# A change to a kernel

A Trainium2 kernel in raw Bass. Each change is traced through the code before it is run; then its result is given, and at the end why.

## The inputs

From the reference program:

~~~python
D_MODEL = 1024
BATCH = 1
SEQ = 256
DEPTH = 2
N_GMLP_GROUPS = 8
GMLP_GROUP_DIM = 64
GMLP_WIDTH = N_GMLP_GROUPS * GMLP_GROUP_DIM
CHUNK = 128
N_SB_HEADS = 8
SB_HEAD_DIM = 64
SB_WIDTH = N_SB_HEADS * SB_HEAD_DIM
SB_BLOCK = 128
EVEN_IN_WIDTH = 2 * GMLP_WIDTH + 3 * SB_WIDTH
EVEN_MIX_WIDTH = GMLP_WIDTH + SB_WIDTH
CONV_WIDTH = D_MODEL
CONV_K = 3
N_GROUPS = 4
EXPERTS_PER_GROUP = 8
N_EXPERTS = N_GROUPS * EXPERTS_PER_GROUP
EXPERT_TOP_K = 2
EXPERT_FF = 512
EPS = 1e-6
N_EVEN = (DEPTH + 1) // 2
N_ODD = DEPTH // 2
kernel_name = "hybrid_gmlp_stickbreak_shortconv_hmoe"
_drawn_inputs = setup_inputs
def setup_inputs(seed: int = 0) -> dict:
    key = jax.random.key(seed)
    ks = jax.random.split(key, 18)
    f32 = jnp.float32
    nrm = lambda k, shape, scale: jax.random.normal(k, shape, f32) * scale
    return {
        "x": jax.random.normal(ks[0], (BATCH, SEQ, D_MODEL), f32),
        "even_w_in": nrm(ks[1], (N_EVEN, D_MODEL, EVEN_IN_WIDTH), D_MODEL ** -0.5),
        "even_w_out": nrm(ks[2], (N_EVEN, EVEN_MIX_WIDTH, D_MODEL), EVEN_MIX_WIDTH ** -0.5),
        "gmlp_w_s": nrm(ks[3], (N_EVEN, N_GMLP_GROUPS, CHUNK, CHUNK), CHUNK ** -0.5),
        "gmlp_b_s": 1.0 + nrm(ks[4], (N_EVEN, N_GMLP_GROUPS, CHUNK), 0.1),
        "gmlp_v_gain": 1.0 + nrm(ks[5], (N_EVEN, N_GMLP_GROUPS, GMLP_GROUP_DIM), 0.05),
        "odd_w_in": nrm(ks[6], (N_ODD, D_MODEL, 3 * CONV_WIDTH), D_MODEL ** -0.5),
        "odd_conv_w": nrm(ks[7], (N_ODD, CONV_K, CONV_WIDTH), CONV_K ** -0.5),
        "odd_w_out": nrm(ks[8], (N_ODD, CONV_WIDTH, D_MODEL), CONV_WIDTH ** -0.5),
        "norm_mix": 1.0 + nrm(ks[9], (DEPTH, D_MODEL), 0.05),
        "norm_ffn": 1.0 + nrm(ks[10], (DEPTH, D_MODEL), 0.05),
        "router_group": nrm(ks[11], (DEPTH, D_MODEL, N_GROUPS), D_MODEL ** -0.5),
        "router_expert": nrm(ks[12], (DEPTH, N_GROUPS, D_MODEL, EXPERTS_PER_GROUP), D_MODEL ** -0.5),
        "w_gate": nrm(ks[13], (DEPTH, N_EXPERTS, D_MODEL, EXPERT_FF), D_MODEL ** -0.5),
        "w_up": nrm(ks[14], (DEPTH, N_EXPERTS, D_MODEL, EXPERT_FF), D_MODEL ** -0.5),
        "w_down": nrm(ks[15], (DEPTH, N_EXPERTS, EXPERT_FF, D_MODEL), EXPERT_FF ** -0.5),
        "norm_final": 1.0 + nrm(ks[16], (D_MODEL,), 0.05),
    }
def setup_inputs(seed=0):
    import zlib
    import numpy as np
    out = dict(_drawn_inputs(seed))
    spreads = {}
    factors = {}
    for name, (base, spread) in spreads.items():
        noise = np.random.default_rng([zlib.crc32(name.encode()), seed]).standard_normal(out[name].shape)
        drawn = base * np.exp(spread * noise) if base else spread * noise
        out[name] = __import__('jax').numpy.asarray(drawn.astype(out[name].dtype))
    for name, factor in factors.items():
        out[name] = (out[name] * factor).astype(out[name].dtype)
    return out
~~~

## The kernel

This version passes the check below. Parts that the changes do not touch are left out, as marked.

~~~python
from contextlib import ExitStack, contextmanager
import concourse.bass as bass
from concourse import mybir
F32 = mybir.dt.float32
F32R = mybir.dt.float32r
BF16 = mybir.dt.bfloat16
I32 = mybir.dt.int32
ALU = mybir.AluOpType
ACT = mybir.ActivationFunctionType
AX_X = mybir.AxisListType.X
P = 128
D = 1024
S = 256
TT = S // P
# ... lines 15 to 20 left out
NE = G * EG
FF = 512
CAP = 32
NP = P // CAP
FP = FF // NP
DP = D // NP
# ... lines 27 to 89 left out
def trunk(nc, x_in, even_first, even_second, even_w_in, even_w_out, gmlp_w_s, gmlp_b_s, columns,
          odd_first, odd_w_in, odd_w_out, norm_gains, router, expert_weights_in, last_down, norm_final, out):
    with ExitStack() as ctx:
# ... lines 93 to 96 left out
        def sb_halves(name, cols, pieces=1):
            with ExitStack() as first:
                halves = [first.enter_context(nc.sbuf_tensor(f"{name}_halves{i}", [P, cols // pieces], F32R))
# ... lines 100 to 150 left out
        cmb = temp(TT * P)
        yy = temp(DP)
# ... lines 153 to 199 left out
        quarter_landed = [sem(f"quarter_landed{j}") for j in range(NP)]
# ... lines 201 to 235 left out
        gate_ready = sem("gate_ready")
        o_ready = sem("o_ready")
        pc_ready, pc_taken = sem("pc_ready"), sem("pc_taken")
        ph_ready, y_made = sem("ph_ready"), sem("y_made")
        pb_ready = sem("pb_ready")
        logits_ready, tops_ready, exps_ready = sem("logits_ready"), sem("tops_ready"), sem("exps_ready")
        chosen_ready, rank_ready, extra_ready = sem("chosen_ready"), sem("rank_ready"), sem("extra_ready")
        counts_ready = sem("counts_ready")
        sel_ready, gathered = sem("sel_ready"), sem("gathered")
        xg_turned, xg_ready = sem("xg_turned"), sem("xg_ready")
        wsel_ready, cmb_turned, cmb_ready = sem("wsel_ready"), sem("cmb_turned"), sem("cmb_ready")
        gu_ready, silu_ready, h_ready = sem("gu_ready"), sem("silu_ready"), sem("h_ready")
        hhT_ready, y_ready, yy_ready = sem("hhT_ready"), sem("y_ready"), sem("yy_ready")
        xs = [{n: sem(f"x{n}{l}") for n in (
            "landed", "gate", "sel", "gathered", "raw", "xg", "gu", "silu", "h", "hhT", "turned", "evac", "y", "yy", "done")}
            for l in range(2)]
        block = ctx.enter_context(nc.Block())
        def slot(n):
            return ring[:, place(n) * SLOT:(place(n) + 1) * SLOT]
        def wide(n):
            return slot(n).rearrange("p (k f) -> p k f", k=K)
        def tall(n):
            return slot(n).rearrange("p (j d) -> p j d", j=4)
        def lo_slot(n):
            return spare_halves[:, :] if n == L_EVEN else slot_halves[place(n)][:, :]
        def hi_slot(n):
            return slot_halves[place(n - LAG)][:, :]
        def raw_part(n, part):
            ks = pieces(n)[part]
            if n == L_EVEN:
                return w_raw[:, ks.start, :]
            return slot(n)[:, 512 * ks.start:512 * ks.stop]
        def used_up(n):
            if n == HOLE:
                return used_up(L_ODD + 1)
            for l in range(2):
                if L_MOE[l] <= n < L_MOE[l] + PER_MOE:
                    n -= L_MOE[l]
                    if n >= 3 * EARLY:
                        n += 3
                    e, mat = divmod(n, 3)
                    return (gate_used, gu_ready, y_ready)[mat], after(l, e)
            if n < L_MOE[0]:
                return ((q_ready, 2), (k_ready, 2), (vv_ready, 2), (v_ready, 2), (u_ready, 2),
                        (out_half, 1), (o_ready, TT))[n - L_EVEN]
            return ((pc_ready, 2), (ph_ready, 2), (pb_ready, 2), (pc_ready, 4), (ph_ready, 4), (pb_ready, 4),
                    (out_half, 2), (o_ready, 2 * TT + 1))[n - L_ODD]
        def is_split(n):
            return n in SPLIT
        def wait_landed(eng, n):
            eng.wait_ge(landed[place(n)], 16 * single_count(n))
        @contextmanager
        def further(eng):
            total = eng.value_load(extra[0:1, 2 * NE:2 * NE + 1], min_val=0, max_val=MAX_TOTAL)
            @contextmanager
            def each():
                with eng.Fori(0, NE) as e:
                    blocks = eng.value_load(extra[0:1, bass.ds(e, 1)], min_val=0, max_val=MAX_MORE)
                    before = eng.value_load(extra[0:1, bass.ds(e + NE, 1)], min_val=0, max_val=MAX_TOTAL)
                    with eng.If(blocks > 0):
                        with eng.Fori(0, blocks) as r:
                            yield e, r, before + r + 1
                    eng.nop()
            each.total = total
            with eng.If(total > 0):
                yield each
            eng.nop()
# ... lines 303 to 309 stand in the diff
                sp.dma_start(dst, src).then_inc(landed[place(n)], 16)
            def fill(n, src, dst):
                former = n - RING
                if is_split(former + LAG):
                    former += LAG
                if former >= 0:
                    sp.wait_ge(*used_up(former))
                load(n, src, dst)
            def piece_of(flat, ks, width):
                run = flat[P * width * ks.start:P * width * ks.stop]
                return run.rearrange("(p k f) -> p k f", p=P, f=width)
            def load_piece(n, src, part, landed_of):
                ks = pieces(n)[part]
                sp.dma_start(wide(n)[:, ks.start:ks.stop, :], piece_of(src, ks, 512)).then_inc(landed_of[part], 16)
            def load_early(l, i, part, parts):
                w = matrix(l, EARLY, i)
                n = HK // parts
                for half in range(2):
                    k = HK * half + n * part
                    sp.dma_start(early[l][i][half].rearrange("p (k f) -> p k f", k=HK)[:, n * part:n * (part + 1), :],
                                 w[:, k:k + n, :]).then_inc(early_landed[i], 16)
            def load_spare(l):
                sp.wait_ge(*((y_ready, after(l - 1, EARLY)) if l else used_up(L_EVEN)))
                sp.dma_start(spare, matrix(l, EARLY, 2)).then_inc(spare_landed, 16)
            def matrix(l, e, mat):
                w = expert_weights_in[l, e][:, SLOT * mat:SLOT * (mat + 1)]
                return w.rearrange("p (j d) -> p j d", j=4) if mat == 2 else w.rearrange("p (k f) -> p k f", k=K)
            def buffer(n, mat):
                return tall(n) if mat == 2 else wide(n)
            def first(l, i, mat):
                n = entry(l, RING_FIRST[i]) + mat
                fill(n, matrix(l, RING_FIRST[i], mat), buffer(n, mat))
            def second(l, e):
                for mat in range(3):
                    n = entry(l, e) + mat
                    fill(n, matrix(l, e, mat), buffer(n, mat))
            def whole(l, e, i, former):
                at = third(l, (i - 1) % TRI)
                sp.wait_ge(gu_ready, after(l, former))
                sp.dma_start(ring[:, SLOT * 3 * at:SLOT * (3 * at + 2)],
                             expert_weights_in[l, e][:, 0:2 * SLOT]).then_inc(pair_landed[at], 16)
                sp.wait_ge(y_ready, after(l, former))
                sp.dma_start(ring[:, SLOT * (3 * at + 2):SLOT * (3 * at + 3)],
                             expert_weights_in[l, e][:, 2 * SLOT:3 * SLOT]).then_inc(landed[3 * at + 2], 16)
            def turns(l, start, stop):
                with sp.Fori(start, stop) as b:
                    for i in range(TRI):
                        whole(l, b * TRI + i, i, b * TRI + (i - TRI))
            def overflow(l):
                X = xs[l]
                sp.wait_ge(extra_ready, l + 1)
                with further(sp) as each:
                    with each() as (e, r, n):
                        for mat in range(3):
                            sp.wait_ge(X[("done", "gate", "gu")[mat]], n)
                            src = matrix(l, e, mat)
                            if mat < 2:
                                dst = xb.rearrange("p (k f) -> p k f", k=K)
                            else:
                                dst = xb.rearrange("p (j d) -> p j d", j=4)
                            sp.dma_start(dst, src).then_inc(X["landed"], 16)
            def experts(l):
                if l:
                    first(l, 2, 2)
                    load_spare(l)
                first(l, 0, 0)
                first(l, 0, 1)
                if l == 0:
                    load_spare(l)
                first(l, 0, 2)
                first(l, 1, 0)
                if l == 0:
                    first(l, 1, 1)
                sp.wait_ge(*((even_lo, 6), (pb_ready, 4))[l])
                load_early(l, 0, 0, 1)
                first(l, 1, 2 - l)
                first(l, 2, 1 - l)
                load_early(l, 1, 0, 2)
                first(l, 1 + (l == 0), 2 * l)
                first(l, 2, 2 - l)
# ... lines 390 to 406 left out
                for j in range(NP):
# ... lines 408 to 476 left out
        def _(act):
# ... lines 478 to 641 left out
            def expert(l, e):
# ... lines 643 to 645 left out
                act.activation(cmb, BB[:, 0:S], ACT.Copy).then_inc(cmb_ready, 1)
                act.wait_ge(y_ready, after(l, e))
                act.activation(yy, YB[:, 0:DP], ACT.Copy).then_inc(yy_ready, 1)
            def last_experts(l):
                for e in LAST_TWO:
                    act.wait_ge(gu_ready, after(l, e))
                    act.activation(sg, GU[:, 0:FP], ACT.Silu).then_inc(silu_ready, 1)
                    if e == LAST_TWO[1]:
                        act.wait_ge(y_ready, after(l, LAST_TWO[0]))
                        act.activation(yy, YB[:, 0:DP], ACT.Copy).then_inc(yy_ready, 1)
                    act.wait_ge(cmb_turned, after(l, e))
                    act.activation(cmb, BB[:, 0:S], ACT.Copy).then_inc(cmb_ready, 1)
# ... lines 658 to 673 left out
            def more_experts(l):
                X = xs[l]
                act.wait_ge(extra_ready, l + 1)
                with further(act) as each:
                    with each() as (e, r, n):
# ... lines 679 to 681 left out
                        act.activation(cmb, BB[:, 0:S], ACT.Copy).then_inc(X["evac"], 1)
                        act.wait_ge(X["y"], n)
                        act.activation(yy, YB[:, 0:DP], ACT.Copy).then_inc(X["yy"], 1)
# ... lines 685 to 712 left out
        def _(dve):
# ... lines 714 to 989 left out
                link(dve.tensor_tensor(over, counts.unsqueeze(2).to_broadcast([P, NE, MAX_MORE]),
                                       limits.unsqueeze(1).to_broadcast([P, NE, MAX_MORE]), ALU.is_gt))
            def more_blocks(l):
                link(dve.tensor_reduce(more, over, AX_X, ALU.add))
                for buf in sums:
                    link(dve.memset(buf, 0.0))
                link(dve.tensor_copy(sums[0][:, HALO:], more))
                step, n = 1, 0
                while step < NE:
                    src, dst = sums[n % 2], sums[(n + 1) % 2]
                    link(dve.tensor_tensor(dst[:, HALO:], src[:, HALO:], src[:, HALO - step:HALO - step + NE], ALU.add))
                    step, n = 2 * step, n + 1
                total = sums[n % 2]
                link(dve.tensor_copy(extra[:, 0:NE], more))
                link(dve.tensor_tensor(extra[:, NE:2 * NE], total[:, HALO:], more, ALU.subtract))
                link(dve.tensor_copy(extra[:, 2 * NE:], total[:, HALO + NE - 1:]))
                dve.sem_inc(extra_ready, 1)
            def at(e, t):
                return (e + t * (NE + 1))
            def turn_h(to=hhT):
                return dve.transpose(to.rearrange("p (j c) -> p j c", j=NP), hh.rearrange("p (q j) -> p j q", j=NP))
            def choose(i, ranks, e):
                for t in range(TT):
                    last = dve.tensor_scalar(sel[:, t, CAP * i:CAP * (i + 1)], ranks, pos[:, bass.ds(at(e, t), 1)],
                                             rstd[:, t:t + 1], ALU.is_equal, ALU.mult)
                return last
            def turn_gathered(i):
                return dve.transpose(xg[:, i, :, :], XB[:, 0:DP].rearrange("p (q k) -> p k q", k=K))
            def gain_gathered(l, i):
                return dve.tensor_tensor(xg[:, i, :, :], xg[:, i, :, :],
                                         gains[:, 2 * l + 1, :].unsqueeze(2).to_broadcast([P, K, CAP]), ALU.mult)
            def weigh(l, e):
                for t in range(TT):
                    c = at(e, t)
                    last = dve.tensor_scalar(wsel[:, t, :].rearrange("p (n c) -> p n c", n=NP),
                                             count[:, 1:CAP + 1].unsqueeze(1).to_broadcast([P, NP, CAP]),
                                             pos[:, bass.ds(c, 1)], cw[:, bass.ds(c, 1)], ALU.is_equal, ALU.mult)
                return last
            def gather(l, e, i):
                dve.wait_ge(gathered, after(l, e))
                turn_gathered(i).then_inc(xg_turned, 1)
                dve.wait_ge(xg_turned, after(l, e))
                gain_gathered(l, i).then_inc(xg_ready, 1)
            def expert(l, T, i, last=False):
                e = T * TRI + i
                if not last:
                    choose((i + 1) % TRI, count[:, 1:CAP + 1], e + 1).then_inc(sel_ready, 1)
                dve.wait_ge(gu_ready, after(l, e))
                dve.wait_ge(silu_ready, after(l, e))
                dve.tensor_tensor(hh, GU[:, FP:2 * FP], sg, ALU.mult).then_inc(h_ready, 1)
                dve.wait_ge(h_ready, after(l, e))
                turn_h(last_hhT if last else hhT).then_inc(hhT_ready, 1)
                if last:
                    dve.wait_ge(y_ready, after(l, e))
                    dve.tensor_copy(yy, YB[:, 0:DP]).then_inc(yy_ready, 1)
                else:
                    gather(l, e + 1, (i + 1) % TRI)
                    dve.wait_ge(cmb_turned, after(l, e))
                    weigh(l, e + 1).then_inc(wsel_ready, 1)
            def moe(l):
                update(l)
                for t in range(TT):
                    copy_turned(l, t)
                invert(l, 1)
                fillers()
                route(l)
                choose(0, count[:, 1:CAP + 1], 0).then_inc(sel_ready, 1)
                gather(l, 0, 0)
# ... lines 1058 to 1065 stand in the diff
                        for i in range(TRI):
                            expert(l, b, i)
                    if start == 0:
                        more_experts(l)
                for e in range(TURNS * TRI, NE):
                    expert(l, e // TRI, e % TRI, last=e == NE - 1)
            def more_experts(l):
                X = xs[l]
                with further(dve) as each:
                    dve.wait_ge(wsel_ready, after(l, PAUSE + 1))
                    with each() as (e, r, n):
                        dve.wait_ge(X["done"], n)
                        ranks = count[:, bass.ds((r + 1) * CAP + 1, CAP)]
                        choose(SPARE_XG, ranks, e)
                        for t in range(TT):
                            c = at(e, t)
                            last = dve.tensor_scalar(wsel[:, t, :].rearrange("p (n c) -> p n c", n=NP),
                                                     ranks.unsqueeze(1).to_broadcast([P, NP, CAP]),
                                                     pos[:, bass.ds(c, 1)], cw[:, bass.ds(c, 1)], ALU.is_equal, ALU.mult)
                        last.then_inc(X["sel"], 1)
                        dve.wait_ge(X["gathered"], n)
                        turn_gathered(SPARE_XG).then_inc(X["raw"], 1)
                        dve.wait_ge(X["raw"], n)
                        gain_gathered(l, SPARE_XG).then_inc(X["xg"], 1)
                        dve.wait_ge(X["gu"], n)
                        dve.wait_ge(X["silu"], n)
                        dve.tensor_tensor(hh, GU[:, FP:2 * FP], sg, ALU.mult).then_inc(X["h"], 1)
                        dve.wait_ge(X["h"], n)
                        turn_h().then_inc(X["hhT"], 1)
                    dve.wait_ge(X["done"], each.total + 1)
                    weigh(l, PAUSE + 1).then_inc(X["sel"], 1)
                    dve.memset(yy, 0.0).then_inc(X["sel"], 1)
            norm_even(0)
            even()
            moe(0)
            norm_even(2)
            odd()
            moe(1)
            dve.wait_ge(o_ready, 2 * (TT + 1))
            wait_landed(dve, L_GAIN)
            gain = slot(L_GAIN)[:, 0:D].rearrange("p (c d) -> p c d", c=NP)
            for h in (1, 0):
                if h == 0:
                    dve.wait_ge(squared, 1)
                for t in range(TT):
                    last = dve.tensor_tensor(fin[:, t, :].rearrange("p (c d) -> p c d", c=NP)[:, 2 * h:2 * h + 2, :],
                                             psum[:, 2 * h:2 * h + 2, DP * t:DP * (t + 1)], gain[:, 2 * h:2 * h + 2, :], ALU.mult)
                last.then_inc(gained, 1)
            dve.wait_ge(squared, 2)
            dve.tensor_tensor(ssq[:, :], half_ssq[:, 0:2], half_ssq[:, 2:4], ALU.add).then_inc(ssq_ready, 1)
            dve.wait_ge(std_ready, 2 * TT + 1)
            dve.reciprocal(rstd[:, :], ssq[:, :]).then_inc(final_rstd, 1)
            dve.wait_ge(gained, 2)
            dve.wait_ge(final_rstd, 1)
            dve.tensor_scalar(fin[:, 0, :], fin[:, 0, :], rstd[:, 0:1], None, ALU.mult).then_inc(scaled, 1)
        @block.tensor
        def _(pe):
            def column_block(t, k):
                return x[:, t, :].rearrange("p (q k) -> p k q", k=K)[:, k, :]
            def turn_x_odd():
                def turn_x(j, t):
                    for kk in range(2):
                        last = pe.transpose(bank[4 + j][:, kk * S + t * P:kk * S + (t + 1) * P],
                                            column_block(t, 2 * j + kk), ident[:, :])
                    if t:
                        last.then_inc(turned, 1)
                pe.wait_ge(x_ready, TT)
                pe.wait_ge(x_act, TT)
                for j in range(4):
                    for t in range(TT):
                        turn_x(j, t)
            def turn_new_x(t):
                for k in range(K):
                    last = pe.transpose(bank[4 + 2 * t + k // HK][:, P * (k % HK):P * (k % HK + 1)],
# ... lines 1140 to 1149 stand in the diff
            PAIRS = ((0, 0), (0, 1), (1, 0))
            def halves(n, **dims):
                form = "p (k f) -> p k f" if "k" in dims else "p (j d) -> p j d"
                return [w.rearrange(form, **dims) for w in (hi_slot(n), lo_slot(n))]
            def channels(n, banks, ready, between=None):
                l = int(n >= L_ODD)
                first = is_first(n)
                w, h = halves(n, k=K), (hT_hi, hT_lo[l])
                def product(c, k, a, b):
                    return pe.matmul(bank[banks[c // 2]][:, (c % 2) * S:(c % 2 + 1) * S],
                                     w[a][:, k, P * c:P * (c + 1)], h[b][:, k, :],
                                     start=k == 0 and a + b == 0 and not (first and c % 2),
                                     stop=k == K - 1 and a == 1, skip_group_check=first)
                def last_product(c, k, last):
                    if c % 2 and k == K - 1:
                        last.then_inc(ready, 1)
                if not first:
                    pe.wait_ge(w_lo, split_whole(n))
                    for c in range(4):
                        for k in range(K):
                            for a, b in PAIRS:
                                last = product(c, k, a, b)
                        last_product(c, K - 1, last)
                        if between and c == 2:
                            between()
                    return
                for part, ks in enumerate(pieces(n)):
                    if n == L_EVEN:
                        pe.wait_ge(w_hi, split_count(n, part))
                        pe.wait_ge(hi_made, part + 1)
                        for (a, b), (made, count) in zip(PAIRS, ((None, 0), (lo_made, part + 1), (w_lo, split_count(n, part)))):
                            if made:
                                pe.wait_ge(made, count)
                            for c in range(4):
                                for k in ks:
                                    last = product(c, k, a, b)
                                if a:
                                    last_product(c, ks[-1], last)
                        continue
                    pe.wait_ge(w_lo, split_count(n, part))
                    if n != L_EVEN + 1:
                        pe.wait_ge(lo_made, len(PIECES) * l + part + 1)
                    for c in range(4):
                        for k in ks:
                            for a, b in PAIRS:
                                last = product(c, k, a, b)
                        last_product(c, ks[-1], last)
                    if between:
                        between(part)
            def tokens(n, banks, ready, between):
                w, h = halves(n, k=K), (hT_hi, hT_lo[0])
                for t in range(TT):
                    for k in range(K):
                        if t == 0 and k % HK == 0:
                            pe.wait_ge(w_lo, split_count(n, k // HK))
                        for a, b in PAIRS:
                            last = pe.matmul(bank[banks[t]][:, :], h[a][:, k, P * t:P * (t + 1)], w[b][:, k, :],
                                             start=k == 0 and a + b == 0, stop=k == K - 1 and a == 1)
                    last.then_inc(ready, 1)
                    if t == 0:
                        between()
            def project_out(n, l, wait_rows):
                mix = (mix_hi[l], mix_lo[l])
                for r in range(2):
                    w = halves(n + r, j=4)
                    pe.wait_ge(w_lo, split_whole(n + r))
                    order = [(j, t, c) for j in range(4) for t in range(TT) for c in range(2)] if r == 0 else \
# ... lines 1217 to 1234 left out
            def even():
# ... lines 1236 to 1242 left out
                def scores(h0):
                    for h in range(h0, h0 + 4, 2):
                        one_of_two = h % 4 // 2
                        for keys in range(2):
                            for r in range(2):
# ... lines 1248 to 1250 left out
                                pe.matmul(bank[2 * keys + r][:, n * one_of_two:n * (one_of_two + 1)],
                                          kT[rows64, c, lo:lo + P], qT[rows64, c, lo:S],
                                          start=one_of_two == 0, stop=False, skip_group_check=True)
                    for keys in range(2):
                        for r in range(2):
                            n = S - P * keys
                            diagonals = bank[2 * keys + r][:, 0:2 * n].rearrange("p (b t) -> p b t", b=2)[:, :, 0:P]
                            last = pe.matmul(diagonals, ident16[:, :], diag16[:, :].unsqueeze(1).to_broadcast([P, 2, P]),
                                             start=False, stop=False, skip_group_check=True)
                    last.then_inc(z_ready, 1)
                def suffixes(g):
                    for r in range(2):
                        pe.wait_ge(sp_ready, 3 * g + r + 2)
                        pe.matmul(bank[r][:, :], nlin[:, :], att[r], start=False, stop=False, skip_group_check=True)
                    pe.wait_ge(low_lo_made, g + 1)
                    for r in range(2):
                        for half in (low_hi, low_lo):
                            two = half[:, S * r:S * (r + 1)]
                            later = bank[r][:, :].rearrange("p (b t) -> p b t", b=2)[:, :, P:S]
                            last = pe.matmul(later, nones_r[:, :], two.rearrange("p (b t) -> p b t", b=2), start=False,
                                             stop=half is low_lo, skip_group_check=True)
                        last.then_inc(s_ready, 1)
                    for half in (low_hi, low_lo):
                        for r in range(2):
                            last = pe.matmul(bank[2 + r][:, 0:S], nlin_r[:, :], half[:, S * r:S * (r + 1)], start=False,
                                             stop=half is low_lo, skip_group_check=True)
                    last.then_inc(s_ready, 1)
                def values(h0, b):
                    pe.wait_ge(a_ready, 3 * (h0 // 4 + 1))
                    for h in range(h0, h0 + 4, 2):
                        for keys in range(2):
                            for one in (h, h + 1):
                                lo = P * keys
                                n, i = S - lo, h % 4 // 2
                                a = att[2][:, S * (one % 2):S * (one % 2 + 1)] if keys else att[one % 2]
                                o = bank[b][HD * (one % 2):HD * (one % 2 + 1), S * (h % 4 // 2):S * (h % 4 // 2 + 1)]
                                last = pe.matmul(o[:, lo:S], vv[:, keys, HD * one:HD * (one + 1)],
                                                 a[:, n * i:n * (i + 1)], start=keys == 0,
                                                 stop=keys == 1, skip_group_check=True)
                    last.then_inc(av_ready, 1)
                def first_scores():
                    pe.wait_ge(scales_ready, 1)
                    pe.wait_ge(q_taken, 2)
                    pe.wait_ge(k_taken, 2)
                    scores(0)
                tokens(L + 2, (4, 5), vv_ready, first_scores)
                tokens(L + 3, (6, 7), v_ready, lambda: suffixes(0))
                pe.wait_ge(vv_taken, 2)
                pe.wait_ge(v_gelu, 1)
                values(0, 6)
                scores(4)
                channels(L + 4, (4, 5), u_ready, between=lambda: suffixes(1))
                pe.wait_ge(av_taken, 1)
                pe.wait_ge(v_gelu, 2)
                pe.wait_ge(ws_ready, 2)
                pe.wait_ge(vn_ready, 2)
                for j in range(4):
                    for c in range(2):
                        for g in (2 * j, 2 * j + 1):
                            last = pe.matmul(bank[6 + j // 2][HD * (g % 2):HD * (g % 2 + 1),
                                                              S * (j % 2) + P * c:S * (j % 2) + P * (c + 1)],
                                             v[:, c, HD * g:HD * (g + 1)], ws[:, g, :], start=True, stop=True)
                    if j % 2:
                        last.then_inc(gate_ready, 1)
                pe.wait_ge(u_scaled, 1)
                values(4, 4)
                project_out(L + 5, 0, lambda j: pe.wait_ge(even_lo, j + 1 if j < 4 else 4 + (j - 2) // 2))
            def odd():
                L = L_ODD
                for s in range(2):
                    if s:
                        pe.wait_ge(pc_taken, 2)
                    channels(L + 3 * s, (0, 1), pc_ready)
                    if s == 0:
                        scales(1)
                    if s:
                        pe.wait_ge(y_made, 2)
                    channels(L + 3 * s + 1, (2, 3), ph_ready)
                    if s:
                        pe.wait_ge(mix_made, 2)
                    channels(L + 3 * s + 2, (4, 5), pb_ready)
                pe.wait_ge(y_made, 4)
                project_out(L + 6, 1, lambda j: pe.wait_ge(mix_lo_made, j // 2 + 1))
            def gate_up(w_of, block_of, lo):
                for k in range(K):
                    for part in range(NP):
                        last = pe.matmul(GU[CAP * part:CAP * (part + 1), lo:lo + FP], block_of(k),
                                         w_of(k)[:, FP * part:FP * (part + 1)], start=k == 0, stop=k == K - 1)
                return last
            def down(w, h=hhT, wait_part=None):
                for f in range(NP):
                    if wait_part:
                        wait_part(f)
                    for part in range(NP):
# ... lines 1345 to 1356 stand in the diff
                    last = pe.transpose(BB[:, P * t:P * (t + 1)], wsel[:, t, :], ident[:, :])
                return last
            def gather(i):
                for t in range(TT):
                    for part in range(NP):
# ... lines 1362 to 1378 stand in the diff
                pe.wait_ge(sel_ready, after(l, e + 1))
                gather((i + 1) % TRI).then_inc(gathered, 1)
            def expert(l, e, i, wait_weights, w_of, w_down):
                gate_and_up(l, e, wait_weights, w_of, i)
                combine(l, e)
                gather_next(l, e, i)
                pe.wait_ge(hhT_ready, after(l, e))
                wait_weights(2)
                down(w_down).then_inc(y_ready, 1)
            def first_expert(l, e):
                n = entry(l, e)
                expert(l, e, e, lambda mat: wait_landed(pe, n + mat), lambda mat: lambda k: wide(n + mat)[:, k, :],
                       tall(n + 2))
            def early_expert(l):
                halves = [[w.rearrange("p (k f) -> p k f", k=HK) for w in early[l][mat]] for mat in range(2)]
                def wait_weights(mat):
                    if mat < 2:
                        pe.wait_ge(early_landed[mat], (32, 64)[mat] * (l + 1))
                    else:
                        pe.wait_ge(spare_landed, 16 * (l + 1))
                expert(l, EARLY, EARLY, wait_weights, lambda mat: lambda k: halves[mat][k // HK][:, k % HK, :], spare)
            def apart_expert(l, T, i):
                n = entry(l, TRI + i)
                def wait_weights(mat):
                    pe.wait_ge(landed[place(n + mat)], (T + (single_count(n + mat) - 1)) * 16)
                expert(l, T * TRI + i, i, wait_weights, lambda mat: lambda k: wide(n + mat)[:, k, :], tall(n + 2))
            def paired_expert(l, T, i):
                n = entry(l, FINE + i)
                def wait_weights(mat):
                    if mat == 0:
                        pe.wait_ge(pair_landed[place(n) // 3], (T + (whole_count(l, FINE + i) - ROLLED)) * 16)
                    elif mat == 2:
                        pe.wait_ge(landed[place(n + 2)], (T + (single_count(n + 2) - ROLLED)) * 16)
                expert(l, T * TRI + i, i, wait_weights, lambda mat: lambda k: wide(n + mat)[:, k, :], tall(n + 2))
            def last_experts(l):
                e, f = LAST_TWO
                n, z = entry(l, e), entry(l, f)
                gate_and_up(l, e, lambda mat: wait_landed(pe, n + mat), lambda mat: lambda k: wide(n + mat)[:, k, :], e % TRI)
                combine(l, e)
                gather_next(l, e, e % TRI)
                pe.wait_ge(hhT_ready, after(l, e))
                gate_and_up(l, f, lambda mat: wait_landed(pe, z + mat), lambda mat: lambda k: wide(z + mat)[:, k, :], f % TRI)
                wait_landed(pe, n + 2)
                down(tall(n + 2)).then_inc(y_ready, 1)
                combine(l, f)
                pe.wait_ge(hhT_ready, after(l, f))
                down(tall(z + 2), last_hhT, lambda part: pe.wait_ge(quarter_landed[part], 16 * (l + 2))).then_inc(y_ready, 1)
            def moe(l):
                pe.wait_ge(x_new, 3 * l + 1)
                turn_new_x(0)
                pe.wait_ge(x_new, 3 * l + 3)
                turn_new_x(1)
                pe.wait_ge(router_ready, 1)
                for t in range(TT):
                    pe.wait_ge(xT_act, TT * l + t + 1)
                    pe.wait_ge(xT_dve, TT * l + t + 1)
                    for k in range(K):
# ... lines 1436 to 1442 stand in the diff
                pe.matmul(ranks[:, NE:2 * NE], ones16[:, :], chosen[:, 0, :], start=True, stop=False)
                pe.matmul(ranks[:, NE:2 * NE], below16[:, :], chosen[:, 1, :], start=False, stop=True).then_inc(rank_ready, 1)
# ... lines 1445 to 1454 stand in the diff
                    else:
                        first_expert(l, e)
                with pe.Fori(1, ROLLED) as T:
                    for i in range(TRI):
                        apart_expert(l, T, i)
# ... lines 1460 to 1465 stand in the diff
                        paired_expert(l, T, i)
                last_experts(l)
                scatter_result(l, NE - 1).then_inc(o_ready, 1)
            def more_experts(l):
                X = xs[l]
                pe.wait_ge(extra_ready, l + 1)
                with further(pe) as each:
                    xw, xt = xb.rearrange("p (k f) -> p k f", k=K), xb.rearrange("p (j d) -> p j d", j=4)
                    scatter_result(l, PAUSE).then_inc(X["done"], 1)
                    with each() as (e, r, n):
                        pe.wait_ge(X["sel"], n)
                        gather(SPARE_XG).then_inc(X["gathered"], 1)
                        pe.wait_ge(X["xg"], n)
                        for mat in range(2):
                            pe.wait_ge(X["landed"], n * 48 - 16 * (2 - mat))
                            gate_up(lambda k: xw[:, k, :], lambda k: xg[:, SPARE_XG, k, :], FP * mat).then_inc(X[("gate", "gu")[mat]], 1)
                        turn_wsel().then_inc(X["turned"], 1)
                        pe.wait_ge(X["evac"], n)
                        pe.wait_ge(X["hhT"], n)
                        pe.wait_ge(X["landed"], n * 48)
                        down(xt).then_inc(X["y"], 1)
                        pe.wait_ge(X["yy"], n)
                        scatter().then_inc(X["done"], 1)
                    pe.wait_ge(X["sel"], each.total + 2)
            pe.wait_ge(nones_ready, 1)
            keep_busy(9)
            even()
            moe(0)
            turn_x_odd()
            odd()
            moe(1)
def kernel(**inputs):
    import numpy as np
    import concourse.bacc as bacc
    from concourse.bass_utils import run_bass_kernel_spmd
    given = {name: np.asarray(a) for name, a in inputs.items()}
    def column_blocks(w):
        return w.reshape(P, K, -1, 512).transpose(2, 0, 1, 3)
    def row_blocks(w):
        return w.reshape(-1, 4, P, D).transpose(0, 2, 1, 3)
    def by_partition(rows):
        return rows.reshape(len(rows), P, -1).transpose(1, 0, 2)
    taps = given["odd_conv_w"][0].reshape(CONV * K, P).T
    v_gains = given["gmlp_v_gain"][0].reshape(4, P).T
    router_expert = given["router_expert"].transpose(0, 2, 1, 3).reshape(2, D, NE)
    even_in, odd_in = column_blocks(given["even_w_in"][0]), column_blocks(given["odd_w_in"][0])
    def in_pieces(block, cuts):
        return np.concatenate([block[:, ks.start:ks.stop].ravel() for ks in cuts])
    laid_out = {
        "x": given["x"],
        "even_first": in_pieces(np.concatenate([given["x"][0].T.reshape(P, K, S), even_in[2]], axis=2), OPENING),
        "even_second": in_pieces(even_in[3], QUARTERS),
        "even_w_in": even_in,
        "even_w_out": row_blocks(given["even_w_out"][0]),
        "gmlp_w_s": given["gmlp_w_s"][0].transpose(2, 0, 1),
        "gmlp_b_s": given["gmlp_b_s"],
        "columns": np.concatenate([taps, v_gains], axis=1),
        "odd_first": in_pieces(odd_in[2], QUARTERS),
        "odd_w_in": odd_in,
        "odd_w_out": row_blocks(given["odd_w_out"][0]),
        "norm_gains": by_partition(np.stack([given[name][l] for l in range(2) for name in ("norm_mix", "norm_ffn")])),
        "router": np.concatenate([given["router_group"], router_expert], axis=2).reshape(2, P, K, G + NE).transpose(1, 0, 2, 3),
        "expert_weights": np.concatenate([given[name].reshape(2, NE, P, SLOT) for name in ("w_gate", "w_up", "w_down")], axis=3),
        "last_down": given["w_down"][:, NE - 1].reshape(2, P, NP, D).transpose(0, 2, 1, 3),
        "norm_final": given["norm_final"],
    }
    nc = bacc.Bacc("TRN2", target_bir_lowering=False, num_devices=1, dynamic_dma_scratch_size=256)
# ... lines 1533 to 1540 left out
~~~

## The check

Each version is built for the chip and then run in the instruction-level simulator with its race detector on. The run must end, and the outputs must be finite and agree with the reference within bounds. A version can fail by a data race, a semaphore race, a deadlock, NaN or inf, wrong values, a read of memory that it has not written, or a refusal by the build. The simulator fills memory that was never written with NaN and refuses most reads of bytes that still belong to an earlier tile.

## Change 1, to the kernel above

~~~diff
--- before.py
+++ after.py
@@ -303,7 +303,7 @@
         def after(l, e):
             return e + (NE * l + 1)
         def after_z(l, e):
-            return e + ((NE + 1) * l + 2)
+            return e + (NE * l + 1)
         @block.sync
         def _(sp):
             def load(n, src, dst):
@@ -1058,8 +1058,6 @@
                 expert_weights(l)
                 over_capacity(l)
                 weigh(l, 0).then_inc(wsel_ready, 1)
-                dve.memset(cmb, 0.0).then_inc(cmb_ready, 1)
-                dve.memset(yy, 0.0).then_inc(yy_ready, 1)
                 more_blocks(l)
                 for start, stop in ((0, MIDDLE), (MIDDLE, TURNS)):
                     with dve.Fori(start, stop) as b:
@@ -1140,10 +1138,10 @@
                                         column_block(t, k), ident[:, :])
                     if k % HK == HK - 1:
                         last.then_inc(x_turned, 1)
-            def put_x(t, parts):
-                for part in parts:
+            def put_x(t):
+                for part in range(NP):
                     pe.matmul(bank[part][:, DP * t:DP * (t + 1)], ident[:, :], x[:, t, DP * part:DP * (part + 1)],
-                              start=t == 0, stop=False, skip_group_check=True)
+                              start=False, stop=False, skip_group_check=True)
             def keep_busy(times):
                 for _ in range(times):
                     pe.matmul(bank[0][:, 0:P], nones[:, :], nones[:, :], start=True, stop=True)
@@ -1345,12 +1343,12 @@
                         last = pe.matmul(YB[CAP * part:CAP * (part + 1), 0:DP], h[:, CAP * f:CAP * (f + 1)],
                                          w[:, f, DP * part:DP * (part + 1)], start=f == 0, stop=f == NP - 1)
                 return last
-            def scatter():
+            def scatter(first=False):
                 for t in range(TT):
                     for part in range(NP):
                         r = slice(CAP * part, CAP * (part + 1))
                         last = pe.matmul(bank[part][:, DP * t:DP * (t + 1)], cmb[r, P * t:P * (t + 1)], yy[r, :],
-                                         start=False, stop=False, skip_group_check=True)
+                                         start=first and t == 0, stop=False, skip_group_check=True)
                 return last
             def turn_wsel():
                 for t in range(TT):
@@ -1362,17 +1360,18 @@
                         last = pe.matmul(XB[CAP * part:CAP * (part + 1), 0:DP], sel[:, t, CAP * i:CAP * (i + 1)],
                                          x[:, t, DP * part:DP * (part + 1)], start=t == 0, stop=t == TT - 1)
                 return last
-            def scatter_result(l, e):
+            def scatter_result(l, e, first=False):
                 pe.wait_ge(yy_ready, after_z(l, e))
                 pe.wait_ge(cmb_ready, after_z(l, e))
-                return scatter()
+                return scatter(first)
             def gate_and_up(l, e, wait_weights, w_of, i):
                 pe.wait_ge(xg_ready, after(l, e))
                 for mat, used in enumerate((gate_used, gu_ready)):
                     wait_weights(mat)
                     gate_up(w_of(mat), lambda k: xg[:, i, k, :], FP * mat).then_inc(used, 1)
             def combine(l, e):
-                scatter_result(l, e - 1)
+                if not isinstance(e, int) or e:
+                    scatter_result(l, e - 1, first=isinstance(e, int) and e == 1)
                 pe.wait_ge(wsel_ready, after(l, e))
                 turn_wsel().then_inc(cmb_turned, 1)
             def gather_next(l, e, i):
@@ -1436,7 +1435,7 @@
                         last = pe.matmul(bank[4 + t][:, 0:G + NE], xT[:, k, P * t:P * (t + 1)], rw[:, l, k, :],
                                          start=k == 0, stop=k == K - 1)
                     last.then_inc(logits_ready, 1)
-                put_x(0, range(NP))
+                keep_busy(6)
                 pe.wait_ge(chosen_ready, TT * (l + 1))
                 ranks = XB[:, RANKS:RANKS + TT * NE]
                 pe.matmul(ranks[:, 0:NE], below16[:, :], chosen[:, 0, :], start=True, stop=True)
@@ -1445,10 +1444,10 @@
                 for t in range(TT):
                     last = pe.matmul(BB[:, 0:NE], ones16[:, :], chosen[:, t, :], start=t == 0, stop=t == TT - 1)
                 last.then_inc(counts_ready, 1)
-                put_x(1, range(0, NP // 2))
+                keep_busy(2)
                 pe.wait_ge(sel_ready, after(l, 0))
                 gather(0).then_inc(gathered, 1)
-                put_x(1, range(NP // 2, NP))
+                keep_busy(3)
                 for e in range(TRI):
                     if e == EARLY:
                         early_expert(l)
@@ -1460,6 +1459,8 @@
                 with pe.Fori(ROLLED, MIDDLE) as T:
                     for i in range(TRI):
                         paired_expert(l, T, i)
+                for t in range(TT):
+                    put_x(t)
                 more_experts(l)
                 with pe.Fori(MIDDLE, TURNS) as T:
                     for i in range(TRI):
~~~

### Trace

1. The diff, in order.
   - `after_z` becomes `e + (NE * l + 1)`: the thresholds on `yy_ready` and `cmb_ready`.
   - `moe` on the vector queue loses both memsets (`cmb`, `yy`) and their increments.
   - `put_x(t)` covers all four parts and uses `start=False`: banks 0 to 3.
   - `scatter(first)` sets `start=first and t == 0`: banks 0 to 3, reads `cmb`, `yy`.
   - `scatter_result` forwards `first`. `combine` skips e = 0 and passes `first` at e = 1.
   - `moe` on the PE: the three early `put_x` calls become `keep_busy(6)`, `keep_busy(2)`, `keep_busy(3)`, which write bank 0, columns 0:128.
   - Both `put_x` calls move between the `MIDDLE` loop and `more_experts(l)`.

2. Counts on `cmb_ready`. Removed: one increment per layer. Remaining: `act.activation(cmb, ...).then_inc(cmb_ready, 1)` once per expert, so 32 per layer with NE = 4 · 8 = 32. Layer 0, e = 1: `combine` waits for `after_z(0, 0)` = 1, which is expert 0's copy. A middle trip, e = 10, waits for 10, which is expert 9's copy. The final `scatter_result(0, 31)` waits for 32. Layer 1, e = 1 waits for 33, which is 32 plus expert 0. Every threshold names exactly the copy that is needed.

3. Counts on `yy_ready`. ACT increments for experts 0 to 30, the copy for `LAST_TWO[0]` being made inside the second trip of `last_experts`. The vector queue's `dve.tensor_copy(yy, ...)` supplies number 32. Can two engines' increments arrive in either order? The vector copy waits for `y_ready` of expert 31. That product follows `combine(l, f)` on the PE, which has already waited for `yy_ready` of expert 30. In layer 1, ACT's first increment follows `y_ready` 33, and the PE reaches that only after `scatter_result(0, 31)` waited for 32. The increments are therefore ordered with each other and with the waits.

4. Does skipping e = 0 leave someone waiting? `combine(l, 0)` still waits for `wsel_ready` and increments `cmb_turned`, so ACT's `cmb` copy and the vector queue's `dve.wait_ge(cmb_turned, after(l, e))` proceed. Expert 0 reaches `down(...).then_inc(y_ready, 1)`, and ACT then makes `yy`. At e = 1 the PE waits for those two copies, neither of which needs anything later from the PE. There is no cycle. ACT's lines 643 to 645 and 658 to 673 are not printed.

5. Are `cmb` and `yy` overwritten while still read, with the memsets gone? ACT writes `cmb` of expert e after `cmb_turned` of e, incremented by the last `turn_wsel` transpose, which stands behind the scatter of e − 1 in the PE queue. The Trainium skill's TensorE page says matmuls start and complete in program order, so the increment covers the scatter's reads. `yy` is written after `y_ready`, and `down` also stands behind that scatter. For layer 1, expert 0, the preceding reader is layer 0's `scatter_result(l, NE - 1)`, again ahead in the PE queue.

6. First read of `cmb` and `yy`. Formerly the zeros were scattered. Now the first reader is the scatter at e = 1, after ACT copied `BB[:, 0:S]` into all of `cmb` and `YB[:, 0:DP]` into all of `yy`. `turn_wsel` fills both 128-column halves of `BB`, and `down` writes all four 32-partition parts of `YB`. Nothing unwritten is read.

7. Which calls have `first` true? In `for e in range(TRI)`, e is a Python int, and both `first_expert(l, e)` and `early_expert(l)` pass an int. So e = 1 gets `first=True`, whichever function handles it. In the Fori loops e is `T * TRI + i`; if it is an expression, `not isinstance(e, int)` short-circuits to a scatter with `first` false. If a loop variable were an int, e would still exceed 1. `last_experts` passes ints near 30: a scatter, `first` false.

8. PSUM bits at the first scatter. t = 0: each `bank[part][:, 0:256]` is written with `start=True` on 128 partitions, which clears the bits of the whole 2 KiB bank in all four quadrants and then sets columns 0:256. t = 1: columns 256:512 have clear bits and `start=False`, so they are overwritten. No second `start` touches a bank, because t is the outer loop and the flag is false for t = 1. Stale bits left by `keep_busy` in bank 0 vanish at that clear. Later scatters accumulate.

9. `put_x` now runs with `start=False` after experts 1 up to the end of the `MIDDLE` loop have scattered. All 512 columns of each bank have their bits set, so x is added. It is added once per token block: t = 0 into 0:256, t = 1 into 256:512. The sum differs from the old one by fp32 ordering only.

10. Is x still intact there? `gather_next` reads x right through to expert 30's step, after this point, so the kernel needs x unmodified for longer than `put_x` does. The printed consumers of the finished sum wait for `o_ready`, raised after the last scatter. Overlap with the next layer's update is closed by that.

11. Does `more_experts` disturb it? `scatter_result(l, PAUSE)` and the inner `scatter()` use `first` false. Afterwards the vector queue zeroes `yy` and PE waits for `each.total + 2`; the following `combine` repeats the scatter with zeros. Its threshold `after_z(l, PAUSE)` has already been met. When total is 0 the scatter is the real one. Both cases keep x and the earlier results.

12. `keep_busy` in its new places. It writes bank 0 with `start=True, stop=True`. Could another engine still use bank 0? The first call stands where `put_x(0, range(NP))` wrote all four banks, behind the same `x_new` and transpose waits, and nothing printed in the router stage reads bank 0: logits use `bank[4 + t]`, and ranks and counts use `XB` and `BB`. Nothing of value is in bank 0, since x now comes later. Its calls all precede expert 0, hence the first scatter.

13. The operand `nones` is first guarded by `pe.wait_ge(nones_ready, 1)`. Its allocation is in omitted lines, so whether its bytes are reused later cannot be read; its product is discarded either way, but a reuse would matter for ordering. This is the one unseen point.

14. Row tiles. Scatter part r uses partitions 32r to 32r + 31 and only `bank[r]`. The PSUM page warns of different row tiles writing one bank at the same time. `put_x` uses all 128 rows, so it shares every row group with the scatters around it and cannot run beside them as a separate row tile. Its placement between whole experts adds no such pair.

15. Weighing. Thresholds, ordering, bits and data all agree. The riskiest new access is the scatter at e = 1 starting the banks; it is closed by `start=first and t == 0` together with the waits for expert 0's copies. The residual doubt is the lifetime of `nones` and the unprinted ACT lines. The forecast is a pass.

Verdict before the run: it passes the check (chance of passing: 88 in 100).

### Result

The version passed the check.

## Why change 1 passed

A near version failed with a data race:

~~~text
RaceCondition: Single-core race (core 0)
WRITE(m) without proper synchronization with prior op WRITE(m) which is DVE instruction #124, but this WRITE is only synchronized with DVE instructions through #123.
Prior Instruction I-1542 : DVE Memset out=[dt.float32@m_set+1600:[[5128, 128], [1, 256]]] mode=Const constant=0  update:S[cmb_ready]++1
Current Instruction I-886 : ACT Activation wait:S[cmb_turned]>=R[Activation_tmp_881] out=[dt.float32@m_set+1600:[[5128, 128], [1, 256]]] in=[dt.float32@psum_set+3584:[[4096, 128], [1, 256]], 0, 1, 0] func=ActivationFunctionType.Copy  update:S[cmb_ready]++1
~~~

From that version to this one:

~~~diff
--- before.py
+++ after.py
@@ -304,5 +304,5 @@
             return e + (NE * l + 1)
         def after_z(l, e):
-            return e + ((NE + 1) * l + 2)
+            return e + (NE * l + 1)
         @block.sync
         def _(sp):
@@ -1059,6 +1059,4 @@
                 over_capacity(l)
                 weigh(l, 0).then_inc(wsel_ready, 1)
-                dve.memset(cmb, 0.0).then_inc(cmb_ready, 1)
-                dve.memset(yy, 0.0).then_inc(yy_ready, 1)
                 more_blocks(l)
                 for start, stop in ((0, MIDDLE), (MIDDLE, TURNS)):
~~~

The place most easily broken is the first write of `cmb` by ACT. In the kernel before the change, `combine(l, 0)` ran `scatter_result(l, e - 1)`, whose `pe.wait_ge(cmb_ready, after_z(l, e))` waited for the memset before `turn_wsel` raised `cmb_turned`. ACT waits for `cmb_turned`, so it stood behind the memset.

This change skips that scatter at expert 0. The near version skipped it too but kept `dve.memset(cmb, 0.0).then_inc(cmb_ready, 1)`. The PE then waited only for `wsel_ready`, raised before the memset. The message shows this: ACT is ordered through DVE #123 (likely the last `weigh` instruction), while the memset is #124. The message names only `cmb`. The `yy` memset did not have this gap: ACT's `yy` copy waits for `y_ready`, and the PE's `down` stands behind `pe.wait_ge(hhT_ready, after(l, e))`, which the vector queue raises after that memset.

The passing version deletes both memsets and lowers `after_z` to `e + (NE * l + 1)`, so each wait names the real copy. The zeros are not needed: the first scatter reads ACT's copies and starts the banks with `start=first and t == 0`.

The deciding rule, from the message, is that two writes of the same bytes on different engines need a semaphore chain between them. The chain itself is read from the code.

On a chip. No chip run of this version is shown, and a pass in the simulator leaves that open.

The trace in hindsight. The forecast was right. Steps 2 and 5 decided it: step 2's counts of 1, 10, 32 and 33 hold on recount, and step 5 puts ACT's write behind `cmb_turned`. No step that bears on the verdict is found false. Step 9 is off by one: `combine` at e scatters expert e − 1, so the scatters done before `put_x` begin with expert 0, and the `MIDDLE` loop's last expert is scattered only afterwards; all 512 columns have their bits set either way. Step 13's "the one unseen point" is too strong, since step 4 itself names unprinted ACT lines.

Step 5 treats earlier readers and does not state that skipping expert 0 alone would have unordered the memset, which is what the near version shows. It also leaves out what else may have held the bytes of `temp(TT * P)`, whose definition is left out.

Steps 4, 10 and 13 rest partly on left-out lines: ACT's `expert`, the update of x, and the allocation of `nones`. The pass settles those doubts for the simulator only.

To carry over. When a change skips a first-iteration consumer, find each initialising write whose order to a later writer ran through that consumer's wait; the write and its semaphore count must go with it, or another chain must order it.
